# A change to a kernel

A Trainium2 kernel in raw Bass. Each change is traced through the code before it is run; then its result is given, and at the end why.

## The inputs

From the reference program:

~~~python
D_MODEL = 1024
BATCH = 1
SEQ = 512
DEPTH = 2
N_MIXERS = 3
N_HEADS = 8
HEAD_DIM = 128
WIDTH = N_HEADS * HEAD_DIM
ROPE_THETA = 10000.0
NORM_EPS = 1e-6
Q_BLOCK = 128
MOBA_BLOCK = 256
MOBA_TOPK = 3
MOBA_Q_CHUNK = 8
DIFF_SUB_DIM = HEAD_DIM // 2
DIFF_LAMBDA_STD = 0.1
kernel_name = "hybrid_moba_fox_diffattn_gated"
_drawn_inputs = setup_inputs
def setup_inputs(seed: int = 0) -> dict:
    key = jax.random.key(seed)
    ks = jax.random.split(key, 20)
    na, nbl, nc = _layers_of(0), _layers_of(1), _layers_of(2)
    f32 = jnp.float32
    w_in_scale = D_MODEL ** -0.5
    w_out_scale = WIDTH ** -0.5
    def gain(k, shape):
        return 1.0 + 0.02 * jax.random.normal(k, shape, f32)
    return {
        "x": jax.random.normal(ks[0], (BATCH, SEQ, D_MODEL), f32),
        "norm_g": gain(ks[1], (DEPTH, D_MODEL)),
        "w_out": jax.random.normal(ks[2], (DEPTH, WIDTH, D_MODEL), f32) * w_out_scale,
        "a_w_in": jax.random.normal(ks[3], (na, D_MODEL, 4 * WIDTH), f32) * w_in_scale,
        "a_q_norm": gain(ks[4], (na, HEAD_DIM)),
        "a_k_norm": gain(ks[5], (na, HEAD_DIM)),
        "b_w_in": jax.random.normal(ks[6], (nbl, D_MODEL, 4 * WIDTH + N_HEADS), f32) * w_in_scale,
        "b_f_bias": jax.random.uniform(ks[7], (nbl, N_HEADS), f32, minval=1.0, maxval=4.0),
        "b_q_norm": gain(ks[8], (nbl, HEAD_DIM)),
        "b_k_norm": gain(ks[9], (nbl, HEAD_DIM)),
        "c_w_in": jax.random.normal(ks[10], (nc, D_MODEL, 4 * WIDTH), f32) * w_in_scale,
        "c_q_norm": gain(ks[11], (nc, DIFF_SUB_DIM)),
        "c_k_norm": gain(ks[12], (nc, DIFF_SUB_DIM)),
        "c_lambda_q1": DIFF_LAMBDA_STD * jax.random.normal(ks[13], (nc, DIFF_SUB_DIM), f32),
        "c_lambda_k1": DIFF_LAMBDA_STD * jax.random.normal(ks[14], (nc, DIFF_SUB_DIM), f32),
        "c_lambda_q2": DIFF_LAMBDA_STD * jax.random.normal(ks[15], (nc, DIFF_SUB_DIM), f32),
        "c_lambda_k2": DIFF_LAMBDA_STD * jax.random.normal(ks[16], (nc, DIFF_SUB_DIM), f32),
        "c_subln": gain(ks[17], (nc, HEAD_DIM)),
    }
def setup_inputs(seed=0):
    import zlib
    import numpy as np
    out = dict(_drawn_inputs(seed))
    spreads = {}
    factors = {'norm_g': 5.593, 'a_q_norm': 8.0, 'a_k_norm': 8.0, 'b_q_norm': 8.0, 'b_k_norm': 8.0}
    for name, (base, spread) in spreads.items():
        noise = np.random.default_rng([zlib.crc32(name.encode()), seed]).standard_normal(out[name].shape)
        drawn = base * np.exp(spread * noise) if base else spread * noise
        out[name] = __import__('jax').numpy.asarray(drawn.astype(out[name].dtype))
    for name, factor in factors.items():
        out[name] = (out[name] * factor).astype(out[name].dtype)
    return out
~~~

## The kernel

This version passes the check below. Parts that the changes do not touch are left out, as marked.

~~~python
from contextlib import ExitStack
import concourse.bass as bass
import concourse.mybir as mybir
P = 128
SEQ = 512
DM = 1024
HEADS = 8
LAYERS = 2
# ... lines 9 to 14 stand in the diff
RAW = 4
EPS = 1e-6
SCALE = float(P) ** -0.5
MASKED = -3.0e38
LO_ROW = 32
# ... lines 20 to 26 left out
S_AT = {3: (3, 0), 2: (4, 0), 1: (5, 0), 0: (5, 256)}
T_ORDER = (3, 2, 1, 0)
PT_AT = {0: (3, 0), 1: (4, 0), 2: (5, 0), 3: (5, 256)}
P_COL = {t: sum(P * (u + 1) for u in range(t)) for t in range(TILES)}
PT_COL = {j: sum(SEQ - P * i for i in range(j)) for j in range(TILES)}
# ... lines 32 to 34 left out
def build_trunk(nc, x, norm_g, w_out, a_w_in, a_q_norm, a_k_norm, b_w_in, b_f_bias, b_q_norm,
                b_k_norm, rope_cos, rope_sin, out):
    with ExitStack() as ctx:
        def sb(name, shape, dt=F32):
            return ctx.enter_context(nc.sbuf_tensor(name, shape, dt))
        def sem(name):
            return ctx.enter_context(nc.semaphore(name))
        xs = sb("xs", [P, TILES, DM])
# ... lines 43 to 50 stand in the diff
             nc.sbuf_tensor("xn_2", [P, DM], F32) as xn_2:
            pass
        yT_hi = sb("yT_hi", [P, HEADS, SEQ], F32R)
        yT_lo = sb("yT_lo", [P, HEADS, SEQ], F32R)
        qkn = sb("qkn", [P, TILES, 2, P])
        rot = sb("rot", [P, 2, 2, P])
        v_hi = sb("v_hi", [P, 2, TILES, P], F32R)
        v_lo = sb("v_lo", [P, 2, TILES, P], F32R)
        qkT_hi = sb("qkT_hi", [P, 2, SEQ], F32R)
        qkT_lo = sb("qkT_lo", [P, 2, SEQ], F32R)
        probs = sb("probs", [P, TRI])
        pT_hi = sb("pT_hi", [P, TRI], F32R)
        pT_lo = sb("pT_lo", [P, TRI], F32R)
        gz = sb("gz", [P, 2, SEQ])
        cos_t = sb("cos_t", [P, TILES, 2, P])
        sin_t = sb("sin_t", [P, TILES, 2, P])
        crows = sb("crows", [P, SEQ], F32R)
        pick = sb("pick", [P, 2, P], F32R)
        ident = sb("ident", [P, P])
# ... lines 70 to 77 stand in the diff
        msq = sb("msq", [P, 2, 2])
        rstd = sb("rstd", [P, 2, 2])
        power = sb("power", [P, 2])
        eps = sb("eps", [P, 2])
        negmax = sb("negmax", [P, TILES])
        rowsum = sb("rowsum", [P, TILES])
        rinv = sb("rinv", [P, TILES])
        banks = ctx.enter_context(nc.psum_tensor("banks", [P, 8, SEQ], F32))
        Z_BANK, QT_BANK, Y_BANK = 2, 6, 7
        GAIN_BANKS = (2, 5)
        FORGET_BANK = 4
        x_in = [sem(f"x_in{t}") for t in range(TILES)]
        small_in = sem("small_in")
# ... lines 91 to 94 left out
        gain_in = [sem(f"gain_in{n}") for n in range(LAYERS)]
        qk_gain_in = sem("qk_gain_in")
        first_in = [sem(f"first_in{k}") for k in range(KC)]
# ... lines 98 to 103 left out
        whi_set = sem("whi_set")
# ... lines 105 to 112 left out
        hTlo_set = sem("hTlo_set")
        a_done = sem("a_done")
        ssq_set = sem("ssq_set")
        vhi_set = sem("vhi_set")
# ... lines 117 to 119 left out
        rot_set = sem("rot_set")
# ... lines 121 to 132 left out
        pTlo_set = sem("pTlo_set")
# ... lines 134 to 143 left out
        f_done = sem("f_done")
        f_step = sem("f_step")
        f_act = sem("f_act")
        wf_split = sem("wf_split")
# ... lines 148 to 151 left out
        def wait(eng, s, n):
            if not isinstance(n, int) or n > 0:
                eng.wait_ge(s, n)
        def f32(ap):
            return ap.bitcast(F32)
        def bcast(ap, n):
            return ap.unsqueeze(1).broadcast_to([ap.shape[0], n, ap.shape[1]])
        def qkv_bank(layer, h, t):
            return (0, 1, 3, 4)[t] if layer == 0 and isinstance(h, int) and h == 0 else t % 2
        def raw_chunk(j, k):
# ... lines 162 to 167 stand in the diff
            return QT_BANK if c == 0 and t == 3 else t
        out_parts = [(unit_bank(c, t), t, slice(c * CH, (c + 1) * CH)) for c in range(OUT_CHUNKS) for t in range(TILES)]
        bank, t, cols = out_parts.pop()
# ... lines 171 to 179 stand in the diff
            if t == 0 or (layer == 1 and t % 2 == 0):
                return qkn[:, :, :, :].rearrange("p a b n -> p (a b n)")
            return probs[:, 0:DM]
        def heads_loop(eng, layer, first, period, last):
            first(layer)
# ... lines 185 to 188 left out
            last(layer)
        @block.sync
        def _(sp):
            w_in = (a_w_in, b_w_in)
            def load_job(layer, h, src_of):
                j = JOBS * layer + h
                for k in range(KC):
                    sp.wait_ge(wlo_set, KC * j + k - RAW + 1)
                    load_chunk(w_raw[:, k % RAW, :], src_of(k), raw_in[k % RAW])
            def load_chunk(dst, src, loaded):
                if len(src.shape) == 3:
                    dst = dst.rearrange("p (g n) -> p g n", n=P)
                sp.dma_start(dst, src).then_inc(loaded, 16)
            def load_first(ks):
                for k in ks:
# ... lines 204 to 209 left out
            def out_src(layer, c):
                return lambda k: w_out[layer, k * P:(k + 1) * P, c * CH:(c + 1) * CH]
            def load_x(t):
                sp.dma_start(xs[:, t, :], x[0, t * P:(t + 1) * P, :]).then_inc(x_in[t], 16)
            def load_second():
                for k in range(RAW):
                    load_chunk(w_raw[:, k, :], head_src(0, 1)(k), raw_in[k])
                sp.wait_ge(wlo_set, 4)
                sp.wait_ge(wlo_odd, 1)
                for k in range(RAW, KC):
                    load_chunk(first_raw[:, k - RAW, :], head_src(0, 1)(k), first_in[k - RAW])
            def load_tables():
                for m in range(2):
                    sp.dma_start(gains[:, m, :], (a_q_norm, a_k_norm)[m][0].partition_broadcast(P)).then_inc(tables_in, 16)
                sp.dma_start(cos_t[:, :, 1, :], rope_cos.rearrange("(t p) n -> p t n", p=P)).then_inc(tables_in, 16)
# ... lines 225 to 231 stand in the diff
            load_x(1)
            load_first(range(KC))
            load_x(2)
            load_x(3)
            load_tables()
            load_second()
            load_forget()
            sp.wait_ge(wlo_odd, 2 * len(DVE_FIRST))
            for layer in range(LAYERS):
                with sp.Fori(0 if layer else 2, HEADS) as h:
                    load_job(layer, h, head_src(layer, h))
                for c in range(OUT_CHUNKS):
                    load_job(layer, HEADS + c, out_src(layer, c))
                if layer + 1 < LAYERS:
                    sp.wait_ge(ylo_set, HEADS * (layer + 1))
                    sp.dma_start(gz[:, :, :].rearrange("p a n -> p (a n)"),
# ... lines 248 to 253 stand in the diff
            sp.wait_ge(out_saved, 16 * len(out_parts))
        @block.tensor
        def _(pe):
            def three(dst, pairs, first, last):
                n = len(pairs)
                for m, ((ah, al), (bh, bl)) in enumerate(pairs):
                    pe.matmul(dst, ah, bh, start=first and m == 0, stop=False)
                    pe.matmul(dst, ah, bl, start=False, stop=False)
                    mm = pe.matmul(dst, al, bh, start=False, stop=last and m == n - 1)
                return mm
            def warm_up():
                for _ in range(WARM_UPS):
                    pe.transpose(banks[:, Y_BANK, 0:P], ident[:, :], ident[:, :])
            def spread_gain():
                pe.wait_ge(ones_row, 1)
                pe.wait_ge(gain_in[0], 16)
                for half in range(2):
                    pe.matmul(banks[:, GAIN_BANKS[half], :], f32(pick[0:1, 0, :]), gz[0:1, half, :],
# ... lines 272 to 275 left out
            def turn_half(layer, t, half):
# ... lines 277 to 279 left out
                wait(pe, hTlo_set, 2 * (n - 1 - (layer == 0 and t < 3)) + half + 1)
                for k in range(4):
                    c = half * 4 + k
                    mm = pe.transpose(banks[:, turn_bank(layer, t) + half, k * P:(k + 1) * P],
                                      buf[:, c * P:(c + 1) * P], ident[:, :])
                mm.then_inc(hT_turned, 1)
            def qkv_part(layer, h, slot, t, ks):
# ... lines 287 to 300 stand in the diff
                        qkv_part(layer, h, slot, t, (k,))
                    return
                if t == 0:
                    pe.wait_ge(wlo_set, KC * (JOBS * layer + h + 1))
                qkv_part(layer, h, slot, t, range(KC))
            def first_w(j, k):
                if k in DVE_FIRST:
                    pe.wait_ge(wlo_odd, len(DVE_FIRST) * j + DVE_FIRST.index(k) + 1)
                else:
                    pe.wait_ge(wlo_set, KC * j + sum(by for n, by in POOL_FIRST.items() if n <= k))
            def zproj(layer, h, slot):
# ... lines 312 to 318 stand in the diff
                g = HEADS * layer + h
                pe.wait_ge(qkn_set, TILES * (g + 1))
                wait(pe, qkTlo_set, 2 * g)
                wait(pe, y_gated, g)
                for m in range(2):
                    for t in range(TILES):
                        mm = pe.transpose(banks[:, QT_BANK + m, t * P:(t + 1) * P], qkn[:, t, m, :], ident[:, :])
                    mm.then_inc(qk_turned, 1)
            def scores(layer, h, s):
                g = HEADS * layer + h
                pe.wait_ge(qkTlo_set, 2 * (g + 1))
                wait(pe, pTlo_set, 3 * g)
# ... lines 331 to 333 left out
                for t in T_ORDER:
                    bank, col = S_AT[t]
                    w = P * (t + 1)
                    dst = banks[:, bank, col:col + w]
                    rows = slice(t * P, (t + 1) * P)
# ... lines 339 to 344 left out
                    mm = pe.matmul(dst, ql, kh, start=False, stop=True)
                    if t != 1:
                        mm.then_inc(s_done, 1)
            def turn_probs(layer, h):
                g = HEADS * layer + h
                pe.wait_ge(probs_set, TILES * (g + 1))
                for js in PT_GROUPS:
                    for j in js:
                        bank, col = PT_AT[j]
                        for t in range(j, TILES):
                            mm = pe.transpose(banks[:, bank, col + (t - j) * P:col + (t - j + 1) * P],
                                              probs[:, P_COL[t] + j * P:P_COL[t] + (j + 1) * P], ident[:, :])
                    mm.then_inc(p_turned, 1)
            def values(layer, h, s):
                g = HEADS * layer + h
                pe.wait_ge(pTlo_set, 3 * (g + 1))
                pe.wait_ge(vlo_set, TILES * (g + 1))
                wait(pe, qkTlo_set, 2 * (g + 1))
                parts = ((v_hi, pT_hi), (v_hi, pT_lo), (v_lo, pT_hi))
                work = [(0, *parts[0]), *((j, *ab) for j in range(1, TILES) for ab in parts),
                        (0, *parts[1]), (0, *parts[2])]
                for n, (j, a, b) in enumerate(work):
                    w = SEQ - j * P
                    mm = pe.matmul(banks[:, Y_BANK, j * P:SEQ], a[:, s, j, :], b[:, PT_COL[j]:PT_COL[j] + w],
                                   start=n == 0, stop=n == len(work) - 1)
                mm.then_inc(y_done, 1)
# ... lines 371 to 393 stand in the diff
                    spread_gain()
                    pe.wait_ge(consts_set, 1)
                    warm_up()
                    turn_hidden(layer, 0)
# ... lines 398 to 404 left out
                    for k in range(3, KC):
                        if k == KC - 1:
# ... lines 407 to 411 left out
                    qkv_part(layer, 0, 0, 2, range(4))
                    turn_hidden(layer, 3)
                    qkv_part(layer, 0, 0, 2, range(4, KC))
                    qkv_part(layer, 0, 0, 3, range(KC))
# ... lines 416 to 426 stand in the diff
                scores(layer, h, s)
                qkv(layer, h + 1, 1 - s, 1)
                qkv(layer, h + 1, 1 - s, 2)
                turn_probs(layer, h)
                qkv(layer, h + 1, 1 - s, 3)
# ... lines 432 to 434 left out
            def last(layer):
# ... lines 436 to 438 left out
                pe.wait_ge(wlo_set, KC * (JOBS * layer + HEADS + 1))
# ... lines 440 to 454 left out
                pe.wait_ge(wlo_set, KC * (JOBS * layer + HEADS + 2))
                for t in range(TILES):
                    pe.wait_ge(x_added, u + 1 + t)
                    if layer + 1 == LAYERS and t == TILES - 1:
                        for part in out_parts[-2:]:
                            project_part(*part)
                    else:
                        project(layer, 1, t, range(HEADS), True, True)
                    if layer + 1 < LAYERS and t >= 1:
                        turn_hidden(layer + 1, t - 1)
            for layer in range(LAYERS):
                heads_loop(pe, layer, first, period, last)
        @block.scalar
        def _(act):
            def split_w(layer, h, slot, ks):
                j = JOBS * layer + h
                for k in ks:
                    if k == 0:
                        if isinstance(h, int) and h < 2:
                            wait(act, o_done, TILES * (OUT_CHUNKS * (layer - 1) + h + 1))
                        else:
                            wait(act, z_done, HEADS * layer + h - 1)
                    raw = raw_chunk(j, k)
                    if isinstance(j, int) and j == 0:
                        act.wait_ge(first_in[k], 16)
                    elif isinstance(j, int) and j == 1:
# ... lines 481 to 487 stand in the diff
                    act.wait_ge(x_in[t], 16)
                else:
                    act.wait_ge(x_added, TILES * OUT_CHUNKS * layer - TILES + t + 1)
                act.activation(hT_hi[:, :, t * P:(t + 1) * P], xs[:, t, :].rearrange("p (k n) -> p k n", k=KC),
                               ACT.Square, scale=DM ** -0.5, accum_out=ssx[:, t, 0:1]).then_inc(xsq_set, 1)
            def square_half(half):
                act.wait_ge(x_half[half], 16)
                sq = act.activation(hT_hi[:, 4 * half:4 * half + 4, 0:P],
                                    xs[:, 0, half * DM // 2:(half + 1) * DM // 2].rearrange("p (k n) -> p k n", k=4),
                                    ACT.Square, scale=DM ** -0.5, accum_out=ssx[:, 0, half:half + 1])
                if half:
                    sq.then_inc(xsq_set, 1)
            def split_hidden(layer, t):
                n = TILES * layer + t
                for half in range(2):
                    act.wait_ge(hT_turned, 2 * n + half + 1)
                    act.activation(hT_hi[:, 4 * half:4 * half + 4, t * P:(t + 1) * P],
                                   banks[:, turn_bank(layer, t) + half, :].rearrange("p (k n) -> p k n", k=4),
                                   ACT.Copy).then_inc(hThi_set, 1)
            def read_qkv(layer, h, s, t):
                a = TILES * (HEADS * layer + h) + t
                act.wait_ge(a_done, a + 1)
# ... lines 510 to 519 stand in the diff
                    act.wait_ge(qk_turned, 2 * g + m + 1)
                    act.activation(qkT_hi[:, m, :], banks[:, QT_BANK + m, :], ACT.Copy).then_inc(qkThi_set, 1)
            def exps(layer, h):
                g = HEADS * layer + h
                wait(act, p_turned, 3 * g)
                for n, t in enumerate(T_ORDER):
                    bank, col = S_AT[t]
                    w = P * (t + 1)
                    act.wait_ge(max_set, TILES * g + (n + 1 if n < 2 else TILES))
                    act.activation(probs[:, P_COL[t]:P_COL[t] + w], banks[:, bank, col:col + w], ACT.Exp,
                                   bias=negmax[:, t:t + 1], accum_out=rowsum[:, t:t + 1]).then_inc(exp_set, 1)
            def split_probs(layer, h):
                g = HEADS * layer + h
                for n, js in enumerate(PT_GROUPS):
                    w = sum(SEQ - j * P for j in js)
                    c = PT_COL[js[0]]
                    act.wait_ge(p_turned, 3 * g + n + 1)
                    act.activation(pT_hi[:, c:c + w], banks[:, PT_AT[js[0]][0], 0:w], ACT.Copy).then_inc(pThi_set, 1)
            def split_y(layer, h):
                g = HEADS * layer + h
                act.wait_ge(y_gated, g + 1)
                act.activation(yT_hi[:, bass.ds(h, 1), :].rearrange("p a n -> p (a n)"), gz[:, 1, :],
                               ACT.Copy).then_inc(yhi_set, 1)
            def exp_z(layer, h):
                g = HEADS * layer + h
                act.wait_ge(z_done, g + 1)
                wait(act, gate_set, g)
                act.activation(gz[:, 0, :], banks[:, Z_BANK, :], ACT.Exp, scale=-1.0).then_inc(ez_set, 1)
            def first(layer):
                if layer == 0:
# ... lines 550 to 563 left out
                    read_qkv(layer, 0, 0, 0)
                    read_qkv(layer, 0, 0, 1)
                    split_w(layer, 1, 1, (0, 1))
                    split_hidden(layer, 3)
                    split_w(layer, 1, 1, (2, 3, 4))
# ... lines 569 to 597 stand in the diff
                split_w(layer, h + 2, s, (0, 1, 2, 3))
                exps(layer, h)
                read_qkv(layer, h + 1, 1 - s, 1)
                split_w(layer, h + 2, s, (4,))
                read_qkv(layer, h + 1, 1 - s, 2)
# ... lines 603 to 607 left out
                exp_z(layer, h + 1)
            def last(layer):
# ... lines 610 to 615 left out
                if layer + 1 < LAYERS:
# ... lines 617 to 621 left out
            for layer in range(LAYERS):
                heads_loop(act, layer, first, period, last)
        @block.vector
        def _(dve):
            def sum_halves():
                dve.wait_ge(xsq_set, 1)
                dve.tensor_scalar(msx[:, 0:1], ssx[:, 0, 0:1], EPS, ssx[:, 0, 1:2], ALU.add, ALU.add).then_inc(xms_set, 1)
# ... lines 629 to 631 left out
            def norm_half(layer, t, half):
                n = TILES * layer + t
                buf = normed(layer, t)
                if layer == 0:
                    dve.wait_ge(gain_spread, half + 1)
                    gain = banks[:, GAIN_BANKS[half], :]
# ... lines 638 to 641 left out
                wait(dve, hT_turned, 2 * (n - 1) if layer or t == 3 else 0)
                cols = slice(half * DM // 2, (half + 1) * DM // 2)
                dve.scalar_tensor_tensor(out=buf[:, cols], in0=xs[:, t, cols], scalar=ssx[:, t, 1:2],
                                         in1=gain, op0=ALU.mult, op1=ALU.mult).then_inc(xn_set, 1)
# ... lines 646 to 648 left out
            def split_half(layer, t, half):
                n = TILES * layer + t
                dve.wait_ge(hThi_set, 2 * n + half + 1)
                dst = slice(4 * half, 4 * half + 4), slice(t * P, (t + 1) * P)
                dve.tensor_tensor(hT_lo[:, dst[0], dst[1]],
                                  banks[:, turn_bank(layer, t) + half, :].rearrange("p (k n) -> p k n", k=4),
                                  f32(hT_hi[:, dst[0], dst[1]]), ALU.subtract).then_inc(hTlo_set, 1)
# ... lines 656 to 662 stand in the diff
                dve.tensor_scalar(gains[:, 0, :], gains[:, 0, :], SCALE, None, ALU.mult).then_inc(tables_set, 1)
# ... lines 664 to 670 stand in the diff
                dve.wait_ge(rstd_set, a + 1)
# ... lines 672 to 695 stand in the diff
                for m in range(2):
                    dve.wait_ge(qkThi_set, 2 * g + m + 1)
                    dve.tensor_tensor(qkT_lo[:, m, :], banks[:, QT_BANK + m, :], f32(qkT_hi[:, m, :]),
                                      ALU.subtract).then_inc(qkTlo_set, 1)
            def maxima(layer, h):
                g = HEADS * layer + h
                def mask_tile(n):
                    t = T_ORDER[n]
                    bank, col = S_AT[t]
                    block_at = banks[:, bank, col + P * t:col + P * (t + 1)]
                    dve.wait_ge(s_done, 3 * g + min(n, 2) + 1)
                    dve.tensor_tensor(block_at, block_at, mask[:, :], ALU.add).then_inc(mask_added, 1)
                wait(dve, exp_set, TILES * g)
                mask_tile(0)
                for n, t in enumerate(T_ORDER):
                    bank, col = S_AT[t]
# ... lines 712 to 714 left out
                    dve.tensor_reduce(negmax[:, t:t + 1], banks[:, bank, col:col + P * (t + 1)], AX.X, ALU.max,
                                      negate=True).then_inc(max_set, 1)
            def normalise(layer, h):
# ... lines 718 to 721 left out
                for n, t in enumerate(T_ORDER):
                    p = probs[:, P_COL[t]:P_COL[t] + P * (t + 1)]
                    dve.wait_ge(rinv_set, TILES * g + n + 1)
                    dve.tensor_scalar(p, p, rinv[:, t:t + 1], None, ALU.mult).then_inc(probs_set, 1)
            def split_probs(layer, h):
                g = HEADS * layer + h
                for n, js in enumerate(PT_GROUPS):
                    w = sum(SEQ - j * P for j in js)
                    c = PT_COL[js[0]]
                    dve.wait_ge(pThi_set, 3 * g + n + 1)
                    dve.tensor_tensor(pT_lo[:, c:c + w], banks[:, PT_AT[js[0]][0], 0:w], f32(pT_hi[:, c:c + w]),
                                      ALU.subtract).then_inc(pTlo_set, 1)
            def gate_y(layer, h):
# ... lines 735 to 737 left out
                dve.tensor_tensor(gz[:, 1, :], banks[:, Y_BANK, :], gz[:, 1, :], ALU.mult).then_inc(y_gated, 1)
            def low_y(layer, h):
# ... lines 740 to 742 left out
                dve.tensor_tensor(yT_lo[:, row, :].rearrange("p a n -> p (a n)"), gz[:, 1, :],
                                  f32(yT_hi[:, row, :].rearrange("p a n -> p (a n)")),
                                  ALU.subtract).then_inc(ylo_set, 1)
            def silu(layer, h):
                g = HEADS * layer + h
                dve.wait_ge(ez_set, g + 1)
                dve.tensor_scalar(gz[:, 0, :], gz[:, 0, :], 1.0, None, ALU.add).then_inc(ez1_set, 1)
            def silu_part(layer, h, n):
                g = HEADS * layer + h
                part = gz[:, 0, n * P:(n + 1) * P]
                if n == 0:
                    dve.wait_ge(ez1_set, 5 * g + 1)
                dve.reciprocal(part, part).then_inc(ez1_set, 1)
                if n == 3:
                    dve.wait_ge(ez1_set, 5 * g + 5)
                    wait(dve, ylo_set, g)
                    dve.tensor_tensor(gz[:, 1, :], banks[:, Z_BANK, :], gz[:, 0, :], ALU.mult).then_inc(gate_set, 1)
            def set_pick(h, s):
                wait(dve, s_done, 3 * (HEADS + h - 1))
                dve.tensor_scalar(pick[:, s, :], ident[:, :], 0.0, onehot[:, bass.ds(h, 1)],
                                  ALU.mult, ALU.add).then_inc(pick_set, 1)
            def add_unit(layer, u):
                c, t = divmod(u, TILES)
                n = TILES * OUT_CHUNKS * layer + u
                dve.wait_ge(o_done, n + 1)
                part = xs[:, t, c * CH:(c + 1) * CH]
                dve.tensor_tensor(part, banks[:, unit_bank(c, t), :], part, ALU.add).then_inc(x_added, 1)
            def add_part(n, bank, t, cols):
# ... lines 771 to 790 stand in the diff
                                  ALU.subtract).then_inc(c_set, 1)
            def first(layer):
                if layer == 0:
                    sum_halves()
                    norm_x(layer, 0)
# ... lines 796 to 806 left out
                    split_v(layer, 0, 0, 0)
                    split_v(layer, 0, 0, 1)
                    split_hidden(layer, 3)
                    dve.wait_ge(tables_set, 2)
                    norm_qk(layer, 0, 0)
                    norm_qk(layer, 0, 1)
                    split_v(layer, 0, 0, 2)
                    norm_qk(layer, 0, 2)
                    split_first_w(1, (3,))
                    split_v(layer, 0, 0, 3)
# ... lines 817 to 838 stand in the diff
                    split_c()
                split_qk(layer, 0)
            def period(layer, h, s):
                silu(layer, h)
                silu_part(layer, h, 0)
                split_v(layer, h + 1, 1 - s, 0)
                norm_qk(layer, h + 1, 0)
# ... lines 846 to 848 left out
                split_v(layer, h + 1, 1 - s, 1)
                norm_qk(layer, h + 1, 1)
# ... lines 851 to 853 left out
                split_v(layer, h + 1, 1 - s, 2)
                norm_qk(layer, h + 1, 2)
                split_v(layer, h + 1, 1 - s, 3)
                gate_y(layer, h)
                norm_qk(layer, h + 1, 3)
# ... lines 859 to 862 left out
            def last(layer):
# ... lines 864 to 873 left out
                if layer + 1 == LAYERS:
                    for n, part in enumerate(out_parts):
                        add_part(n, *part)
# ... lines 877 to 884 left out
            for layer in range(LAYERS):
                heads_loop(dve, layer, first, period, last)
        @block.gpsimd
        def _(pool):
            def split_w(layer, h, slot, ks, by=1):
                j = JOBS * layer + h
# ... lines 891 to 897 stand in the diff
                if n > 0:
                    pool.wait_ge(xsq_set, n + 1)
                    pool.tensor_tensor(msx[:, t:t + 1], ssx[:, t, 0:1], eps[:, 0:1], ALU.add).then_inc(xms_set, 1)
                pool.wait_ge(xms_set, n + 1)
                pool.tensor_tensor(ssx[:, t, 1:2], msx[:, t:t + 1], power[:, 0:1],
                                   ALU.pow).then_inc(xrs_set, 1)
            def rstd_qk(layer, h, t):
                a = TILES * (HEADS * layer + h) + t
                pool.wait_ge(ssq_set, a + 1)
                wait(pool, qkn_set, a - 1)
                pool.tensor_tensor(msq[:, t % 2, :], ssq[:, t % 2, :], eps[:, :], ALU.add).then_inc(msq_set, 1)
                pool.wait_ge(msq_set, a + 1)
                pool.tensor_tensor(rstd[:, t % 2, :], msq[:, t % 2, :], power[:, :], ALU.pow).then_inc(rstd_set, 1)
            pool.memset(f32(pick[0:1, 0, :]), 1.0).then_inc(ones_row, 1)
            pool.memset(ident[:, :], 0.0)
# ... lines 913 to 919 stand in the diff
            pool.affine_select(out=ident[:, :], in_=ident[:, :], compare_op=ALU.not_equal, fill=1.0, base=0,
                               pattern=[[-1, P]], channel_multiplier=1)
            pool.affine_select(out=mask[:, :], in_=mask[:, :], compare_op=ALU.is_ge, fill=MASKED, base=0,
                               pattern=[[-1, P]], channel_multiplier=1)
# ... lines 924 to 929 left out
            def first(layer):
                if layer == 0:
# ... lines 932 to 940 left out
                    for m in range(2):
                        for a in range(2):
                            pool.tensor_tensor(sin_t[:, :, m, a * half:(a + 1) * half],
                                               sin_t[:, :, 1, a * half:(a + 1) * half],
                                               bcast(gains[:, m, (1 - a) * half:(2 - a) * half], TILES), ALU.mult)
                        folded = pool.tensor_tensor(cos_t[:, :, m, :], cos_t[:, :, 1, :],
                                                    bcast(gains[:, m, :], TILES), ALU.mult)
# ... lines 948 to 958 left out
                pool.memset(ones, 1.0).then_inc(ones_set, 1)
# ... lines 960 to 972 left out
            def last(layer):
                split_w(layer, HEADS + 1, 1, range(KC))
                if layer + 1 < LAYERS:
# ... lines 976 to 978 left out
            for layer in range(LAYERS):
                heads_loop(pool, layer, first, period, last)
_INS = ["x", "norm_g", "w_out", "a_w_in", "a_q_norm", "a_k_norm", "b_w_in", "b_f_bias", "b_q_norm", "b_k_norm"]
_OUT = ((1, SEQ, DM), "float32")
def rope_constants():
# ... lines 984 to 986 left out
    ang = np.arange(SEQ, dtype=np.float32)[:, None] * inv.astype(np.float32)[None, :]
    cos, sin = np.cos(ang).astype(np.float32), np.sin(ang).astype(np.float32)
    assert cos.shape == (SEQ, half)
# ... lines 990 to 1006 left out
~~~

## The check

Each version is built for the chip and then run in the instruction-level simulator with its race detector on. The run must end, and the outputs must be finite and agree with the reference within bounds. A version can fail by a data race, a semaphore race, a deadlock, NaN or inf, wrong values, a read of memory that it has not written, or a refusal by the build. The simulator fills memory that was never written with NaN and refuses most reads of bytes that still belong to an earlier tile.

## Change 1, to the kernel above

~~~diff
--- before.py
+++ after.py
@@ -9,6 +9,9 @@
 TILES = SEQ // P
 KC = DM // P
 CH = 4 * P
+W_AT = 16
+F_AT = W_AT - HEADS
+WIDE = W_AT + CH
 OUT_CHUNKS = DM // CH
 JOBS = HEADS + OUT_CHUNKS
 WARM_UPS = 2
@@ -43,8 +46,8 @@
         hT_hi = sb("hT_hi", [P, KC, SEQ], F32R)
         hT_lo = sb("hT_lo", [P, KC, SEQ], F32R)
         w_raw = sb("w_raw", [P, RAW, CH])
-        w_hi = sb("w_hi", [P, 2, KC, CH], F32R)
-        w_lo = sb("w_lo", [P, 2, KC, CH], F32R)
+        w_hi = sb("w_hi", [P, 2, KC, WIDE], F32R)
+        w_lo = sb("w_lo", [P, 2, KC, WIDE], F32R)
         with nc.sbuf_tensor("first_raw", [P, KC, CH], F32) as first_raw, \
              nc.sbuf_tensor("wf_raw", [P, KC, HEADS], F32) as wf_raw, \
              nc.sbuf_tensor("gains", [P, 2, P], F32) as gains, \
@@ -70,8 +73,6 @@
         mask = sb("mask", [P, P])
         junk = sb("junk", [P, 2, P], BF16)
         onehot = sb("onehot", [P, HEADS])
-        wf = sb("wf", [P, KC, LO_ROW + HEADS], F32R)
-        fbias = sb("fbias", [HEADS, 1])
         ssx = sb("ssx", [P, TILES, 2])
         msx = sb("msx", [P, TILES])
         ssq = sb("ssq", [P, 2, 2])
@@ -162,6 +163,11 @@
             if isinstance(j, int) and j < 2:
                 return first_raw[:, k, :] if j == 0 else (w_raw[:, k, :] if k < RAW else first_raw[:, k - RAW, :])
             return w_raw[:, k % RAW, :]
+        def q_at(layer, h):
+            return HEADS if layer == 1 and isinstance(h, int) and h == 0 else 0
+        def qkv_cols(layer, h, t, first, n=1):
+            at = q_at(layer, h) + first * P
+            return banks[:, qkv_bank(layer, h, t), at:at + n * P]
         def turn_bank(layer, t):
             return 3 if layer == 0 and t == 1 else QT_BANK
         def unit_bank(c, t):
@@ -171,9 +177,10 @@
         out_parts += [(bank, t, slice(cols.start, cols.start + CH // 2)),
                       (QT_BANK, t, slice(cols.start + CH // 2, cols.stop))]
         spare = sin_t[:, :, :, :].rearrange("p a b n -> p (a b n)")
-        f_lo, f_all = spare[0:HEADS, 0:SEQ], spare[0:HEADS, SEQ:2 * SEQ]
-        f_exp = rot[:, :, :, :].rearrange("p a b n -> p (a b n)")[0:HEADS, :]
+        f_all = spare[0:HEADS, SEQ:2 * SEQ]
+        f_log = rot[:, 0, 0, :].rearrange("p (f t h) -> p f t h", f=4, t=TILES)
         ones = cos_t[:, :, :, :].rearrange("p a b n -> p (a b n)")[0:HEADS, SEQ:2 * SEQ]
+        fbias = cos_t[:, 1, 0, 0:HEADS]
         def normed(layer, t):
             if layer == 0 and t == 2:
                 return xn_2[:, :]
@@ -225,7 +232,6 @@
                 sp.dma_start(sin_t[:, :, 1, :], rope_sin.rearrange("(t p) n -> p t n", p=P)).then_inc(tables_in, 16)
             def load_forget():
                 sp.dma_start(wf_raw[:, :, :], b_w_in[0, :, 4 * DM:].rearrange("(k p) n -> p k n", p=P)).then_inc(small_in, 16)
-                sp.dma_start(fbias[:, :], b_f_bias[0].rearrange("(h o) -> h o", o=1)).then_inc(small_in, 16)
             for half in range(2):
                 cols = slice(half * DM // 2, (half + 1) * DM // 2)
                 sp.dma_start(xs[:, 0, cols], x[0, 0:P, cols]).then_inc(x_half[half], 16)
@@ -248,6 +254,7 @@
                                  norm_g[layer + 1].partition_broadcast(P)).then_inc(gain_in[layer + 1], 16)
                     sp.dma_start(cos_t[:, 0, 0, :], b_q_norm[0].partition_broadcast(P)).then_inc(qk_gain_in, 16)
                     sp.dma_start(cos_t[:, 0, 1, :], b_k_norm[0].partition_broadcast(P)).then_inc(qk_gain_in, 16)
+                    sp.dma_start(fbias, b_f_bias[0].partition_broadcast(P)).then_inc(qk_gain_in, 16)
             for n, (_, t, cols) in enumerate(out_parts):
                 sp.wait_ge(x_added, TILES * OUT_CHUNKS * (LAYERS - 1) + n + 1)
                 sp.dma_start(out[0, t * P:(t + 1) * P, cols], xs[:, t, cols]).then_inc(out_saved, 16)
@@ -287,14 +294,18 @@
                 for k in ks:
                     if isinstance(h, int) and h == 0 and k % 4 == 0:
                         pe.wait_ge(hTlo_set, 2 * (TILES * layer + t) + k // 4 + 1)
-                    mm = three(banks[:, qkv_bank(layer, h, t), 0:3 * P],
+                    cols = slice(W_AT - q_at(layer, h), W_AT + 3 * P)
+                    mm = three(banks[:, qkv_bank(layer, h, t), 0:cols.stop - cols.start],
                                [((hT_hi[:, k, t * P:(t + 1) * P], hT_lo[:, k, t * P:(t + 1) * P]),
-                                 (w_hi[:, slot, k, 0:3 * P], w_lo[:, slot, k, 0:3 * P]))], k == 0, k == KC - 1)
+                                 (w_hi[:, slot, k, cols], w_lo[:, slot, k, cols]))], k == 0, k == KC - 1)
                 if k == KC - 1:
                     mm.then_inc(a_done, 1)
             def qkv(layer, h, slot, t):
                 a = TILES * (HEADS * layer + h) + t
                 wait(pe, qkn_set, a - 1)
+                if q_at(layer, h):
+                    pe.wait_ge(wf_split, 2)
+                    wait(pe, f_step, t - 1)
                 if isinstance(a, int) and a == TILES:
                     for k in range(KC):
                         first_w(1, k)
@@ -312,7 +323,7 @@
                 g = HEADS * layer + h
                 wait(pe, gate_set, g)
                 mm = three(banks[:, Z_BANK, :],
-                           [((w_hi[:, slot, k, 3 * P:], w_lo[:, slot, k, 3 * P:]),
+                           [((w_hi[:, slot, k, W_AT + 3 * P:], w_lo[:, slot, k, W_AT + 3 * P:]),
                              (hT_hi[:, k, :], hT_lo[:, k, :])) for k in range(KC)], True, True)
                 mm.then_inc(z_done, 1)
             def turn_qk(layer, h):
@@ -371,23 +382,20 @@
             def project(layer, c, t, ks, first, last):
                 mm = three(banks[:, unit_bank(c, t), :],
                            [((yT_hi[:, k, t * P:(t + 1) * P], yT_lo[:, k, t * P:(t + 1) * P]),
-                             (w_hi[:, c, k, :], w_lo[:, c, k, :])) for k in ks], first, last)
+                             (w_hi[:, c, k, W_AT:], w_lo[:, c, k, W_AT:])) for k in ks], first, last)
                 if last:
                     mm.then_inc(o_done, 1)
             def project_part(bank, t, cols):
-                w = slice(cols.start - CH, cols.stop - CH)
-                mm = three(banks[:, bank, 0:w.stop - w.start],
+                w = slice(W_AT + cols.start - CH, W_AT + cols.stop - CH)
+                width = cols.stop - cols.start
+                mm = three(banks[:, bank, 0:width],
                            [((yT_hi[:, k, t * P:(t + 1) * P], yT_lo[:, k, t * P:(t + 1) * P]),
                              (w_hi[:, 1, k, w], w_lo[:, 1, k, w])) for k in range(HEADS)], True, True)
                 mm.then_inc(o_done, 1)
-            def forget():
-                pe.wait_ge(wf_split, 2)
-                pe.wait_ge(hTlo_set, 2 * TILES * LAYERS)
-                pe.wait_ge(pTlo_set, 3 * HEADS)
-                for k in range(KC):
-                    pe.matmul(banks[0:LO_ROW + HEADS, FORGET_BANK, :], wf[:, k, :], hT_hi[:, k, :], start=k == 0, stop=False)
-                    mm = pe.matmul(banks[0:LO_ROW + HEADS, FORGET_BANK, :], wf[:, k, :], hT_lo[:, k, :],
-                                   start=False, stop=k == KC - 1)
+            def turn_forget():
+                pe.wait_ge(f_step, 7)
+                for t in range(TILES):
+                    mm = pe.transpose(banks[0:HEADS, FORGET_BANK, t * P:(t + 1) * P], f_log[:, 3, t, :], ident[:, :])
                 mm.then_inc(f_done, 1)
             def first(layer):
                 if layer == 0:
@@ -416,11 +424,11 @@
                 else:
                     qkv(layer, 0, 0, 0)
                     turn_hidden(layer, TILES - 1)
-                    qkv(layer, 0, 0, 1)
-                    forget()
-                    qkv(layer, 0, 0, 2)
-                    qkv(layer, 0, 0, 3)
+                    for t in range(1, TILES):
+                        qkv(layer, 0, 0, t)
                 zproj(layer, 0, 0)
+                if layer == 1:
+                    turn_forget()
                 turn_qk(layer, 0)
             def period(layer, h, s):
                 qkv(layer, h + 1, 1 - s, 0)
@@ -481,7 +489,7 @@
                         act.wait_ge(first_in[k - RAW] if k >= RAW else raw_in[k], 32 if k >= RAW else 16)
                     else:
                         act.wait_ge(raw_in[k % RAW], 16 * (2 * (j - 1) + k // RAW))
-                    act.activation(w_hi[:, slot, k, :], raw, ACT.Copy).then_inc(whi_set, 1)
+                    act.activation(w_hi[:, slot, k, W_AT:], raw, ACT.Copy).then_inc(whi_set, 1)
             def square_x(layer, t):
                 n = TILES * layer + t
                 if layer == 0:
@@ -510,10 +518,10 @@
                 wait(act, rstd_set, a - 1)
                 wait(act, ssq_set, a)
                 for m in range(2):
-                    sq = act.activation(junk[:, m, :], banks[:, qkv_bank(layer, h, t), m * P:(m + 1) * P],
+                    sq = act.activation(junk[:, m, :], qkv_cols(layer, h, t, m),
                                         ACT.Square, scale=SCALE, accum_out=ssq[:, t % 2, m:m + 1])
                 sq.then_inc(ssq_set, 1)
-                act.activation(v_hi[:, s, t, :], banks[:, qkv_bank(layer, h, t), 2 * P:3 * P], ACT.Copy).then_inc(vhi_set, 1)
+                act.activation(v_hi[:, s, t, :], qkv_cols(layer, h, t, 2), ACT.Copy).then_inc(vhi_set, 1)
             def split_qk(layer, h):
                 g = HEADS * layer + h
                 for m in range(2):
@@ -569,29 +577,28 @@
                     read_qkv(layer, 0, 0, 2)
                     split_w(layer, 1, 1, (5,))
                     read_qkv(layer, 0, 0, 3)
-                    act.wait_ge(small_in, 32)
-                    act.activation(wf[:, :, 0:HEADS], wf_raw[:, :, :], ACT.Copy).then_inc(wf_split, 1)
+                    act.wait_ge(small_in, 16)
+                    act.activation(w_hi[:, 0, :, F_AT:W_AT], wf_raw[:, :, :], ACT.Copy).then_inc(wf_split, 1)
                 else:
                     read_qkv(layer, 0, 0, 0)
                     split_hidden(layer, TILES - 1)
                     split_w(layer, 1, 1, (0, 1))
                     read_qkv(layer, 0, 0, 1)
                     split_w(layer, 1, 1, (2, 3))
-                    act.wait_ge(f_done, 1)
-                    act.activation(f_lo, banks[LO_ROW:LO_ROW + HEADS, FORGET_BANK, :], ACT.Copy).then_inc(f_act, 1)
                     read_qkv(layer, 0, 0, 2)
                     split_w(layer, 1, 1, (4, 5))
-                    act.wait_ge(f_step, 2)
-                    act.activation(f_exp, f_exp, ACT.Exp, scale=-1.0).then_inc(f_act, 1)
-                    act.wait_ge(f_act, 2)
-                    act.activation(f_exp, f_exp, ACT.Ln, bias=1.0).then_inc(f_act, 1)
                     read_qkv(layer, 0, 0, 3)
+                if layer == 1:
+                    act.wait_ge(f_step, 5)
+                    act.activation(f_log[:, 1], f_log[:, 1], ACT.Exp, scale=-1.0).then_inc(f_act, 1)
+                    act.wait_ge(f_step, 6)
+                    act.activation(f_log[:, 2], f_log[:, 1], ACT.Ln).then_inc(f_act, 1)
                 split_w(layer, 1, 1, (6, 7))
+                exp_z(layer, 0)
                 if layer == 1:
-                    act.wait_ge(f_step, 4)
+                    act.wait_ge(f_step, 8)
                     act.wait_ge(consts_set, 1)
                     act.activation(crows[0:HEADS, :], f_all, ACT.Copy).then_inc(chi_set, 1)
-                exp_z(layer, 0)
                 split_qk(layer, 0)
             def period(layer, h, s):
                 read_qkv(layer, h + 1, 1 - s, 0)
@@ -656,7 +663,7 @@
             def split_first_w(j, ks):
                 for k in ks:
                     dve.wait_ge(whi_set, KC * j + k + 1)
-                    dve.tensor_tensor(w_lo[:, j, k, :], raw_chunk(j, k), f32(w_hi[:, j, k, :]),
+                    dve.tensor_tensor(w_lo[:, j, k, W_AT:], raw_chunk(j, k), f32(w_hi[:, j, k, W_AT:]),
                                       ALU.subtract).then_inc(wlo_odd, 1)
             def scale_gain():
                 dve.wait_ge(tables_in, 64)
@@ -664,7 +671,7 @@
             def split_v(layer, h, s, t):
                 a = TILES * (HEADS * layer + h) + t
                 dve.wait_ge(vhi_set, a + 1)
-                dve.tensor_tensor(v_lo[:, s, t, :], banks[:, qkv_bank(layer, h, t), 2 * P:3 * P], f32(v_hi[:, s, t, :]),
+                dve.tensor_tensor(v_lo[:, s, t, :], qkv_cols(layer, h, t, 2), f32(v_hi[:, s, t, :]),
                                   ALU.subtract).then_inc(vlo_set, 1)
             def norm_qk(layer, h, t):
                 a = TILES * (HEADS * layer + h) + t
@@ -672,24 +679,24 @@
                 wait(dve, qkn_set, a - 1)
                 if layer == 1:
                     for m in range(2):
-                        last = dve.scalar_tensor_tensor(out=qkn[:, t, m, :], in0=banks[:, qkv_bank(layer, h, t), m * P:(m + 1) * P],
+                        last = dve.scalar_tensor_tensor(out=qkn[:, t, m, :], in0=qkv_cols(layer, h, t, m),
                                                         scalar=rstd[:, t % 2, m:m + 1], in1=cos_t[:, 0, m, :],
                                                         op0=ALU.mult, op1=ALU.mult)
                     last.then_inc(qkn_set, 1)
                     return
                 for m in range(2):
-                    swapped = banks[:, qkv_bank(layer, h, t), m * P:(m + 1) * P].rearrange("p (a n) -> p a n", a=2)[:, ::-1, :]
+                    swapped = qkv_cols(layer, h, t, m).rearrange("p (a n) -> p a n", a=2)[:, ::-1, :]
                     dve.scalar_tensor_tensor(out=rot[:, t % 2, m].rearrange("p (a n) -> p a n", a=2), in0=swapped,
                                              scalar=rstd[:, t % 2, m:m + 1],
                                              in1=sin_t[:, t, m].rearrange("p (a n) -> p a n", a=2),
                                              op0=ALU.mult, op1=ALU.mult).then_inc(rot_set, 1)
                 dve.wait_ge(rot_set, 4 * a + 2)
                 for m in range(2):
-                    part = banks[:, qkv_bank(layer, h, t), m * P:(m + 1) * P]
+                    part = qkv_cols(layer, h, t, m)
                     dve.scalar_tensor_tensor(out=part, in0=part, scalar=rstd[:, t % 2, m:m + 1], in1=cos_t[:, t, m],
                                              op0=ALU.mult, op1=ALU.mult).then_inc(rot_set, 1)
                 dve.wait_ge(rot_set, 4 * a + 4)
-                dve.tensor_tensor(qkn[:, t, :, :], banks[:, qkv_bank(layer, h, t), 0:2 * P].rearrange("p (m n) -> p m n", m=2),
+                dve.tensor_tensor(qkn[:, t, :, :], qkv_cols(layer, h, t, 0, 2).rearrange("p (m n) -> p m n", m=2),
                                   rot[:, t % 2, :, :], ALU.add).then_inc(qkn_set, 1)
             def split_qk(layer, h):
                 g = HEADS * layer + h
@@ -771,20 +778,26 @@
                 dve.wait_ge(o_done, TILES * OUT_CHUNKS * (LAYERS - 1) + n + 1)
                 dve.tensor_tensor(xs[:, t, cols], banks[:, bank, 0:cols.stop - cols.start], xs[:, t, cols],
                                   ALU.add).then_inc(x_added, 1)
-            def forget_logits():
+            def read_forget(t):
+                dve.wait_ge(a_done, TILES * HEADS + t + 1)
+                dve.tensor_tensor(f_log[:, 0, t, :], banks[:, t % 2, 0:HEADS], fbias[:, :], ALU.add).then_inc(f_step, 1)
+            def log_sigmoid():
+                f, e, ln, lf = (f_log[:, n] for n in range(4))
+                dve.wait_ge(f_step, TILES)
+                dve.scalar_tensor_tensor(out=e, in0=f, scalar=-1.0, in1=f, op0=ALU.mult,
+                                         op1=ALU.max).then_inc(f_step, 1)
                 dve.wait_ge(f_act, 1)
-                dve.scalar_tensor_tensor(out=f_all, in0=banks[0:HEADS, FORGET_BANK, :], scalar=fbias[:, 0:1], in1=f_lo,
-                                         op0=ALU.add, op1=ALU.add).then_inc(f_step, 1)
-                dve.wait_ge(f_step, 1)
-                dve.scalar_tensor_tensor(out=f_exp, in0=f_all, scalar=-1.0, in1=f_all, op0=ALU.mult,
-                                         op1=ALU.max).then_inc(f_step, 1)
+                dve.tensor_scalar(e, e, 1.0, None, ALU.add).then_inc(f_step, 1)
+            def log_forget():
+                f, e, ln, lf = (f_log[:, n] for n in range(4))
+                dve.wait_ge(f_act, 2)
+                dve.scalar_tensor_tensor(out=lf, in0=f, scalar=0.0, in1=ln, op0=ALU.min,
+                                         op1=ALU.subtract).then_inc(f_step, 1)
             def cumulate():
-                dve.wait_ge(f_act, 3)
-                dve.scalar_tensor_tensor(out=f_lo, in0=f_all, scalar=0.0, in1=f_exp, op0=ALU.min,
-                                         op1=ALU.subtract).then_inc(f_step, 1)
-                dve.wait_ge(f_step, 3)
+                dve.wait_ge(f_done, 1)
                 dve.wait_ge(ones_set, 1)
-                dve.tensor_tensor_scan(f_all, ones, f_lo, 0.0, ALU.mult, ALU.subtract).then_inc(f_step, 1)
+                dve.tensor_tensor_scan(f_all, ones, banks[0:HEADS, FORGET_BANK, :], 0.0, ALU.mult,
+                                       ALU.subtract).then_inc(f_step, 1)
             def split_c():
                 dve.wait_ge(chi_set, 1)
                 dve.tensor_tensor(crows[LO_ROW:LO_ROW + HEADS, :], f_all, f32(crows[0:HEADS, :]),
@@ -817,22 +830,23 @@
                     norm_qk(layer, 0, 3)
                     split_first_w(1, (5, 7))
                     dve.wait_ge(wf_split, 1)
-                    dve.tensor_tensor(wf[:, :, LO_ROW:LO_ROW + HEADS], wf_raw[:, :, :], f32(wf[:, :, 0:HEADS]),
+                    dve.tensor_tensor(w_lo[:, 0, :, F_AT:W_AT], wf_raw[:, :, :], f32(w_hi[:, 0, :, F_AT:W_AT]),
                                       ALU.subtract).then_inc(wf_split, 1)
                 else:
-                    dve.wait_ge(qk_gain_in, 32)
+                    dve.wait_ge(qk_gain_in, 48)
                     dve.tensor_scalar(cos_t[:, 0, 0, :], cos_t[:, 0, 0, :], SCALE, None, ALU.mult).then_inc(tables_set, 1)
                     dve.wait_ge(tables_set, 3)
+                    read_forget(0)
                     split_v(layer, 0, 0, 0)
                     split_hidden(layer, TILES - 1)
                     norm_qk(layer, 0, 0)
-                    split_v(layer, 0, 0, 1)
-                    norm_qk(layer, 0, 1)
-                    forget_logits()
-                    split_v(layer, 0, 0, 2)
-                    norm_qk(layer, 0, 2)
-                    split_v(layer, 0, 0, 3)
-                    norm_qk(layer, 0, 3)
+                    for t in range(1, TILES):
+                        read_forget(t)
+                        if t == TILES - 1:
+                            log_sigmoid()
+                        split_v(layer, 0, 0, t)
+                        norm_qk(layer, 0, t)
+                    log_forget()
                     cumulate()
                     dve.wait_ge(consts_set, 1)
                     set_pick(0, 0)
@@ -891,7 +905,7 @@
                 for k in ks:
                     wait(pool, whi_set, KC * j + k + 1)
                     raw = raw_chunk(j, k)
-                    pool.tensor_tensor(w_lo[:, slot, k, :], raw, f32(w_hi[:, slot, k, :]),
+                    pool.tensor_tensor(w_lo[:, slot, k, W_AT:], raw, f32(w_hi[:, slot, k, W_AT:]),
                                        ALU.subtract).then_inc(wlo_set, by)
             def rstd_x(layer, t):
                 n = TILES * layer + t
@@ -913,7 +927,6 @@
             pool.memset(mask[:, :], 0.0)
             pool.memset(onehot[:, :], 0.0)
             pool.memset(f32(crows[:, :]), 0.0)
-            pool.memset(f32(wf[:, :, :]), 0.0)
             pool.memset(eps[:, :], EPS)
             pool.memset(power[:, :], -0.5).then_inc(const_steps, 1)
             pool.wait_ge(const_steps, 1)
~~~

### Trace

1. Hunks in order.
 - Constants: `W_AT=16`, `F_AT=8`, `WIDE=528`.
 - `w_hi`, `w_lo` widen to 528 columns; `wf` and `fbias` tensors go.
 - `q_at`, `qkv_cols`: bank offset 8 for layer 1, head 0.
 - `f_log` in `rot`, `fbias` in `cos_t`; `f_lo`, `f_exp` go.
 - SP: bias DMA moves from `small_in` to `qk_gain_in`.
 - PE: `qkv_part` columns, waits on `wf_split` and `f_step`, z and output projections shifted, `forget` replaced by `turn_forget` (bank 4).
 - ACT: split destinations, forget weights, reads through `qkv_cols`, new Exp/Ln waits, `exp_z` earlier.
 - DVE: shifted splits, `read_forget`, `log_sigmoid`, `log_forget`, a scan from PSUM.
 - Pool: shifted split; the `wf` memset goes.

2. Space. Growth is 2 × 2 × 8 × 16 × 4 = 2048 bytes; `wf` returned 1280 and `fbias` a little. The sum per partition: xs and hT 49152, w_raw 8192, w_hi/w_lo 67584, yT 32768, qkn 4096, rot 2048, v 8192, qkT 8192, probs 5120, pT 10240, gz 4096, cos/sin 8192, crows 2048, pick 1024, ident/mask/junk 1536, onehot 32, ten small tensors 160. Total 212672. The temporary `first_raw` group, 21760, is closed before yT takes its bytes (32768). Against about 208 KiB there is next to nothing left, and less still with the small tensors rounded up to 32. It fits, narrowly.

3. Do the forget columns exist before use? `w_hi[:, 0, :, F_AT:W_AT]` is written by ACT after `small_in` 16, now the only DMA seen on it. DVE writes the same columns of `w_lo` after `wf_split` 1. PE waits `wf_split` 2 when `q_at` is nonzero. Later splits of slot 0 write only `W_AT:`, so columns 8..15 survive layer 0. Columns 0..7 are never read, and slot 1 forget columns are never read. This closes on `pe.wait_ge(wf_split, 2)`.

4. Shapes. For layer 1, h=0, `cols` is 8..400, width 392, inside one 512-column bank. Forget logits land in 0..7, q at 8..135, k at 136..263, v at 264..391; `qkv_cols` gives the same. For other heads width is 384 and offset 0. z uses 400..527 and output uses 16..527, 512 wide. `project_part` shifts its slice by 16. All agree.

5. Is the storage of `f_log` and `fbias` free? `rot[:, 0, 0, :]` has 128 floats = 4×4×8; layer 1's `norm_qk` returns before it uses `rot`, and all layer 0 uses ended before `ylo_set` 8. `fbias` is flat columns 256..263 of `cos_t`; the gains use 0..255 and `ones` 512..1023. Its DMA follows `sp.wait_ge(ylo_set, HEADS * (layer + 1))`, and DVE waits `qk_gain_in` 48 = three DMAs. Both close.

6. Counts on `f_step`: four `read_forget` give 1..4; the absolute value waits 4 and gives 5; ACT waits 5 and gives `f_act` 1; the add of 1 gives 6; ACT waits 6 and gives `f_act` 2; `log_forget` gives 7; PE waits 7 and gives `f_done` 1; the scan gives 8; ACT waits 8 and copies to `crows`. Only DVE increments `f_step` and only ACT `f_act`, so no semaphore race appears.

7. Values. |f|, exp(-|f|), +1, ln, then min(f,0) − ln is log-sigmoid. The transpose takes [128, 8] to [8, 128] per tile. `tensor_tensor_scan` has one PSUM input, `ones` in SBUF, and the same subtract sign as before. Legal and equal in value.

8. Deadlock? DVE stands in `log_sigmoid` at t=3 until ACT reaches Exp. ACT first needs `read_qkv(3)`: `a_done` 36, `rstd_set` 34, `ssq_set` 35. PE's t=3 needs `qkn_set` 34 and `f_step` 2, both produced by DVE at t=0 and 1. ACT's chunks 6, 7 come after Ln, and DVE reached t=3 only after `norm_qk(2)`, which needs `rstd_set` 35 from Pool. Pool's order of `rstd_qk(2)` against chunks 6, 7 is in lines left out. `exp_z` needs `z_done` 9, which PE gives before `turn_forget`, so moving it earlier is right. No cycle is visible.

9. Bank 4: the wait on `pTlo_set` 24 is gone. PE already passed `pe.wait_ge(pTlo_set, 3 * (g + 1))` for g=7 in `values`. Output projection uses banks 0..3 and 6, with bank 5 not touched here. The transposes follow `f_step` 7, and DVE's read follows `f_done`. Closed. Reuse of banks 0 and 1 by t=2, 3 follows `f_step` 1, 2, and t+2 also follows `qkn_set`. Closed.

10. Which engines stand in the qkv bank at once? For t=0, PE raises `a_done` to 33. DVE: `dve.wait_ge(a_done, TILES * HEADS + t + 1)`, then it reads `banks[:, t % 2, 0:HEADS]`. ACT: `act.wait_ge(a_done, a + 1)` with a+1 = 33, then Square over `qkv_cols(layer, h, t, m)`, the same bank 0, all 128 partitions. ACT's other waits, on `rstd_set` and `ssq_set`, concern earlier tiles. Does anything order the two?

11. In the version before, DVE's first touch of that bank was `split_v`, behind `dve.wait_ge(vhi_set, a + 1)`, raised by ACT's last read of the bank. `read_forget` now comes ahead of `split_v`, so that wait no longer covers it. Nothing in ACT waits for `f_step` t+1. For t=1..3 the order of `norm_qk(t-1)` before `read_forget(t)` does not hold ACT either. The columns differ: 0..7 against 8 onward, and both are reads, so no bytes race.

12. The Trainium skill's page "PSUM — Partial Sum Buffer" states that two different engines on one bank × quadrant at once raise `PSUM_COLLISION`, ScalarE-read with VectorE-read included, even at disjoint columns. Both reads here are released by the same increment and cover all four quadrants. The other ACT/DVE pairs printed are kept apart: `split_half` waits `hThi_set`, `silu` waits `ez_set`, and `exps` waits `max_set` to `TILES` for the two tiles sharing bank 5. What the race detector makes of read against read in one bank is not settled by printed lines.

13. Remaining places: `split_c` waits `chi_set`, ACT's `crows` copy waits `consts_set`, and `split_qk` keeps its waits. These close.

14. Weighing. Counts, shapes, storage and values hold; space is narrow but inside the limit. The one open fault is the unordered ACT and DVE access to banks 0 and 1 through `read_forget`, first met at t=0 of layer 1. It is a bank conflict by the hardware rule, though a detector that looks only for writes would let it go. The forecast is a bank conflict, held with moderate confidence.

Verdict before the run: it fails with a data race (chance of passing: 47 in 100).

### Result

The version failed with a data race.

~~~text
PsumBankConflict: PSUM bank conflict (core 0): DVE READ(banks) and the earlier Activation READ(banks) both use PSUM bank 0, partitions 0-31, and nothing orders them: the earlier instruction is Activation instruction #300 and engine DVE is only synchronized with Activation instructions through #297.
Prior Instruction I-2878 : ACT Activation out=[dt.float32r@v_hi_set:[[1024, 128], [1, 128]]] in=[dt.float32@banks_set+264:[[4096, 128], [1, 128]], 0, 1, 0] func=ActivationFunctionType.Copy  update:S[vhi_set]++1
Current Instruction I-3956 : DVE TensorTensor wait:S[a_done]>=33 out=[dt.float32@rot_set:[[512, 128], [1, 8]]] in=[dt.float32@banks_set:[[4096, 128], [1, 8]], dt.float32@cos_t_set+256:[[1024, 128], [1, 8]]] op=AluOpType.add  update:S[f_step]++1
~~~

## Trying a fix

Steps 10 to 12 found it: I-3956, waiting for `a_done` 33, is `read_forget(0)`; I-2878 (Activation #300) is ACT's `v_hi` copy; both use bank 0. Waiting on `vhi_set` at the same count, for every t, orders DVE behind that last ACT read.

~~~diff
--- before.py
+++ after.py
@@ -780,5 +780,5 @@
                                   ALU.add).then_inc(x_added, 1)
             def read_forget(t):
-                dve.wait_ge(a_done, TILES * HEADS + t + 1)
+                dve.wait_ge(vhi_set, TILES * HEADS + t + 1)
                 dve.tensor_tensor(f_log[:, 0, t, :], banks[:, t % 2, 0:HEADS], fbias[:, :], ALU.add).then_inc(f_step, 1)
             def log_sigmoid():
~~~

`vhi_set` 33 to 36 follow ACT's `a_done` waits and its last reads of each bank, so PE's write is covered too. `split_v` waits for the same counts next, so `read_forget` adds no new dependence. PE's `f_step` waits still guard reuse. The space total is unchanged. The remaining risk is a hidden fault, above all a deadlock if the left-out Pool order puts chunks 6 and 7 before `rstd_qk` of tile 2. Chance of passing: 83 in 100.

The patched version passed the check.

The run confirms that the `vhi_set` wait orders `read_forget` behind ACT for all four tiles; the patched version was not run on a chip. It cures the fault and gives up DVE reading the forget logits beside ACT's reads. "`split_v` waits for the same counts next" holds for t=0 to 2; at t=3 `log_sigmoid` comes between, so there the new wait also holds back `log_sigmoid`. That makes no cycle, because ACT raises `vhi_set` 36 in `read_qkv` before it waits for `f_step` 5. The left-out Pool order, a guessed risk, caused no deadlock here.

## Why change 1 failed

The deciding rule is PSUM exclusion by bank and partition group. The Trainium skill's page "PSUM — Partial Sum Buffer" measures a collision for ScalarE and VectorE reads together and says that colliding readers mostly get wrong data.

Before the change, `split_v` gave DVE its `vhi_set` wait ahead of any read of the tile's bank. On a chip the reads would be at risk whenever they overlap; this kernel was not run on one.

The trace in hindsight. The forecast was right. Steps 10 and 11 decided it, and step 12 added the bank rule.

The result settles the doubt of step 12: the checker does report two reads of one bank, and at t=0, as step 14 said. The patched version settles for the check that the space fits, that the waits of step 8 end, and that the storage and values of steps 3 to 7 hold.

Step 8 rested partly on Pool's order in left-out lines. The trace named no second fault, and the run of the patched version showed none.

To carry over. When a PSUM access is added or moved, check that something orders it, before or after, against each access of another engine to the same bank and 32-partition quadrant, reads and disjoint columns included. A producer's increment that releases two readers does not order them against each other.
